# A change to a kernel

A Trainium2 kernel in raw Bass. Each change is traced through the code before it is run; then its result is given, and at the end why.

## The inputs

From the reference program:

~~~python
D_MODEL = 1024
BATCH = 1
SEQ = 512
DEPTH = 2
N_MIXERS = 2
ROPE_THETA = 500000.0
RMS_EPS = 1e-6
Q_BLOCK = 128
MLA_HEADS = 16
MLA_NOPE = 128
MLA_ROPE = 64
MLA_V = 128
MLA_QK = MLA_NOPE + MLA_ROPE
MLA_Q_LORA = 384
MLA_KV_LORA = 256
MLA_IN = MLA_Q_LORA + MLA_KV_LORA + MLA_ROPE + MLA_HEADS * MLA_V
NSA_HEADS = 16
NSA_GROUPS = 4
NSA_HPG = NSA_HEADS // NSA_GROUPS
NSA_DK = 96
NSA_DV = 64
NSA_ROT = NSA_DK // 4
CMP_LEN = 32
CMP_STRIDE = 16
SEL_LEN = 64
N_SELECT = 16
WINDOW = 512
NSA_Q_BLOCK = 64
SEL_FORCE = 1e4
NSA_SIZES = (NSA_HEADS * NSA_DK,
             NSA_GROUPS * NSA_DK, NSA_GROUPS * NSA_DV,
             NSA_GROUPS * NSA_DK, NSA_GROUPS * NSA_DV,
             NSA_GROUPS * NSA_DK, NSA_GROUPS * NSA_DV,
             3 * NSA_HEADS, NSA_HEADS * NSA_DV)
NSA_IN = sum(NSA_SIZES)
kernel_name = "hybrid_mla_nsa_gated_trunk"
_drawn_inputs = setup_inputs
def setup_inputs(seed: int = 0) -> dict:
    key = jax.random.key(seed)
    k = jax.random.split(key, 24)
    n_mla = (DEPTH + N_MIXERS - 1) // N_MIXERS
    n_nsa = (DEPTH + N_MIXERS - 2) // N_MIXERS
    def dense(kk, shape):
        return jax.random.normal(kk, shape, jnp.float32) * shape[-2] ** -0.5
    def gain(kk, shape):
        return 1.0 + 0.05 * jax.random.normal(kk, shape, jnp.float32)
    x = jax.random.normal(k[0], (BATCH, SEQ, D_MODEL), jnp.float32)
    offsets = jax.random.randint(k[1], (BATCH, 1), 0, 1024, dtype=jnp.int32)
    positions = offsets + jnp.arange(SEQ, dtype=jnp.int32)[None, :]
    return {
        "x": x,
        "positions": positions,
        "norm_g": gain(k[2], (DEPTH, D_MODEL)),
        "mla_w_in": dense(k[3], (n_mla, D_MODEL, MLA_IN)),
        "mla_g_cq": gain(k[4], (n_mla, MLA_Q_LORA)),
        "mla_w_uq": dense(k[5], (n_mla, MLA_Q_LORA, MLA_HEADS * MLA_QK)),
        "mla_g_ckv": gain(k[6], (n_mla, MLA_KV_LORA)),
        "mla_w_ukv": dense(k[7], (n_mla, MLA_KV_LORA, MLA_HEADS * (MLA_NOPE + MLA_V))),
        "mla_g_q": gain(k[8], (n_mla, MLA_QK)),
        "mla_g_k": gain(k[9], (n_mla, MLA_QK)),
        "mla_w_out": dense(k[10], (n_mla, MLA_HEADS * MLA_V, D_MODEL)),
        "nsa_w_in": dense(k[11], (n_nsa, D_MODEL, NSA_IN)),
        "nsa_g_q": gain(k[12], (n_nsa, NSA_DK)),
        "nsa_g_k": gain(k[13], (n_nsa, 3, NSA_DK)),
        "nsa_pe_k": 0.02 * jax.random.normal(k[14], (n_nsa, CMP_LEN, NSA_DK), jnp.float32),
        "nsa_w1_k": dense(k[15], (n_nsa, CMP_LEN * NSA_DK, NSA_DK)),
        "nsa_w2_k": dense(k[16], (n_nsa, NSA_DK, NSA_DK)),
        "nsa_pe_v": 0.02 * jax.random.normal(k[17], (n_nsa, CMP_LEN, NSA_DV), jnp.float32),
        "nsa_w1_v": dense(k[18], (n_nsa, CMP_LEN * NSA_DV, NSA_DV)),
        "nsa_w2_v": dense(k[19], (n_nsa, NSA_DV, NSA_DV)),
        "nsa_w_out": dense(k[20], (n_nsa, NSA_HEADS * NSA_DV, D_MODEL)),
    }
def setup_inputs(seed=0):
    import zlib
    import numpy as np
    out = dict(_drawn_inputs(seed))
    spreads = {}
    factors = {'norm_g': 3.798,
     'mla_g_cq': 8.0,
     'mla_g_ckv': 7.961,
     'mla_g_q': 8.0,
     'mla_g_k': 8.0,
     'nsa_g_q': 8.0,
     'nsa_g_k': 8.0,
     'nsa_pe_k': 8.0,
     'nsa_pe_v': 64.0}
    for name, (base, spread) in spreads.items():
        noise = np.random.default_rng([zlib.crc32(name.encode()), seed]).standard_normal(out[name].shape)
        drawn = base * np.exp(spread * noise) if base else spread * noise
        out[name] = __import__('jax').numpy.asarray(drawn.astype(out[name].dtype))
    for name, factor in factors.items():
        out[name] = (out[name] * factor).astype(out[name].dtype)
    return out
~~~

## The kernel

This version passes the check below. Parts that the changes do not touch are left out, as marked.

~~~python
from contextlib import ExitStack
import numpy as np
import concourse.bass as bass
from concourse import mybir
F32 = mybir.dt.float32
F32R = mybir.dt.float32r
BF16 = mybir.dt.bfloat16
I32 = mybir.dt.int32
ACT = mybir.ActivationFunctionType
ALU = mybir.AluOpType
AX = mybir.AxisListType
P = 128
SEQ, DM = 512, 1024
NT = SEQ // P
# ... lines 15 to 19 left out
H = 16
# ... lines 21 to 25 left out
ZZ = H * DV0
# ... lines 27 to 36 left out
QW = H * DK
# ... lines 38 to 43 left out
GW = 3 * H
Z1 = H * DV
# ... lines 46 to 70 left out
def trunk(nc, x, positions, inv_freq, norm_g, mla_w_in, mla_g_cq, mla_w_uq, mla_g_ckv, mla_w_ukv,
          mla_g_q, mla_g_k, mla_w_out, nsa_w_in, nsa_g_q, nsa_g_k, nsa_pe_k, nsa_w1_k, nsa_w2_k,
          nsa_pe_v, nsa_w1_v, nsa_w2_v, nsa_w_out, out):
    with ExitStack() as whole:
# ... lines 75 to 117 left out
        kT_lo = at_slab("kT_lo", 120, [DK, 2, G, SEQ], F32R)
        v_diag = at_slab("v_diag", 53, [P, G, NT, DV])
        kcT = at_slab("kcT", 57, [DK, 2, G, NC], F32R)
        with ExitStack() as layer:
            z_sb = at_slab("z_sb", 0, [P, NT, ZZ])
            with ExitStack() as ctx:
                place = lambda name, off, shape, dt=F32: nc.alloc_sbuf_tensor_at(name, shape, dt, offset=slab_at + 32 * KB + off)
                c_hi = place("c_hi", 0, [P, KQ + KKV, SEQ], F32R)
                c_lo = place("c_lo", 10 * KB, [P, KQ + KKV, SEQ], F32R)
                kpe_sb = place("kpe_sb", 20 * KB, [P, NT, ROPE])
                kpe_ms = place("kpe_ms", 21 * KB, [P, NT, 2])
                ms_x = place("ms_x", 21 * KB + 32, [P, NT])
                ms_c = place("ms_c", 21 * KB + 64, [P, NT, 2])
                negmax = place("negmax", 21 * KB + 128, [P, 2, NT])
                rowsum = place("rowsum", 21 * KB + 160, [P, 2, NT])
                rinv = place("rinv", 21 * KB + 192, [P, NT])
                ms_q = place("ms_q", 21 * KB + 224, [P, NT, 2])
                ms_k = place("ms_k", 21 * KB + 256, [P, NT])
                h_hi = place("h_hi", 22 * KB, [P, DM // P, SEQ], F32R)
                h_lo = place("h_lo", 38 * KB, [P, DM // P, SEQ], F32R)
                qn = place("qn", 22 * KB, [P, QRING, 2, WIDE])
                kv_sb = place("kv_sb", 38 * KB, [P, 4 * NT, WKV])
                c_sb = place("c_sb", 54 * KB, [P, NT, CC])
                junk_x = place("junk_x", 65 * KB, [P, DM])
                junk_c = place("junk_c", 69 * KB, [P, CQ])
                rot_pe = place("rot_pe", 71 * KB, [P, 4, NT, HALF0])
                pos_i = place("pos_i", 75 * KB, [P, NT + 1], I32)
                pos_f = place("pos_f", 75 * KB + 32, [P, NT + 1])
                freq = place("freq", 75 * KB + 64, [P, FREQS])
                ang = place("ang", 76 * KB, [P, (NT + 1) * FREQS])
                turns = place("turns", 77 * KB, [P, (NT + 1) * FREQS])
                red = place("red", 78 * KB, [P, (NT + 1) * FREQS])
                quarter = place("quarter", 79 * KB, [P, (NT + 1) * FREQS])
                g_rows = place("g_rows", 80 * KB, [32, P])
                warm = place("warm", 81 * KB, [P, P])
                zeros = place("zeros", 82 * KB, [P, NT * NC])
                HALF, NZ = CW // 2, ZZ // CW
                h_sum = [(place(f"h_sum_hi{n}", (80 + 8 * n) * KB, [P, KP, HALF], F32R),
                          place(f"h_sum_lo{n}", (84 + 8 * n) * KB, [P, KP, HALF], F32R)) for n in range(3)]
                h_part = [place(f"h_part{n}", (84 + 8 * n) * KB, [P, KP, HALF]) for n in range(3)]
                h_sum4 = place("h_sum4", 65 * KB, [P, KP, HALF])
                w_diff = place("w_diff", 76 * KB, [P, KP, HALF])
                wh_first = place("wh_first", 54 * KB, [P, KQ * WQ + KKV * WKV])
                qkT_hi = [place(f"qkT_hi{a}", (54 + 8 * a) * KB, [P, 4, SEQ], F32R) for a in range(2)]
                qkT_lo = [place(f"qkT_lo{a}", (70 + 8 * a) * KB, [P, 3, SEQ], F32R) for a in range(2)]
                kn = place("kn", 86 * KB, [P, QRING, WIDE])
                rot = place("rotq", 92 * KB, [P, 4, 2, HALF0])
                sq_junk = place("sq_junk", 93 * KB, [P, 2 * QK + NOPE])
                below = [place(f"below{a}", (76 + 8 * a) * KB, [P, SEQ]) for a in range(2)]
                prob = place("prob", 95 * KB, [P, 2, SEQ])
                probT = place("probT", 99 * KB, [P, 2, SEQ])
                pos_loaded, gains_loaded, rows_loaded, clear = (sem(n) for n in (
                    "pos_loaded", "gains_loaded", "rows_loaded", "clear"))
                x_in = [sem(f"x_in{t}") for t in range(NT)]
                made, g_turned, g_copied, x_turned, h_hi_made, h_lo_made = (sem(n) for n in (
                    "made", "g_turned", "g_copied", "x_turned", "h_hi_made", "h_lo_made"))
                table_ready, angle_step, x_squared, r_made = (sem(n) for n in (
                    "table_ready", "angle_step", "x_squared", "r_made"))
                a_landed = [sem(f"a_landed{s}") for s in range(2)]
                a_hi, a_lo, a_lo0, a_used, a_done, c_left = (sem(n) for n in (
                    "a_hi", "a_lo", "a_lo0", "a_used", "a_done", "cx_left"))
                c_squared, c_factor, c_turned, c_hi_made, c_lo_made = (sem(n) for n in (
                    "c_squared", "c_factor", "c_turned", "c_hi_made", "c_lo_made"))
                s_made, s_hi, s_lo = sem("s_made"), sem("s_hi"), sem("s_lo")
                t_made, z_hi, z_lo, z_used, z_copied, z_sum, dve_z = (sem(n) for n in (
                    "t_made", "z_hi", "z_lo", "z_used", "z_copied", "z_sum", "dve_z"))
                kpe_step, pool_a, tables_done = sem("kpe_step"), sem("pool_a"), sem("tables_done")
                head_w = lambda b: b[:, :, :].rearrange("p k c -> p (k c)")[:, 0:KQ * WQ + KKV * WKV]
                wh_hi, wh_lo = [head_w(b) for b in w_hi], [head_w(b) for b in w_lo]
                wh_raw = lambda p: (wh_first, head_w(w_raw[0]), head_w(w_raw[1]))[min(p, 2)]
                score_bank, pt_bank, o_bank = [bank[0], bank[1]], bank[2], bank[3]
                x_bank = [bank[6], bank[7]]
                wq_landed, wq_hi_made, wq_ready = sem("wq_landed"), sem("wq_hi_made"), sem("wq_ready")
                wk_landed, wk_hi_made, wk_ready = sem("wk_landed"), sem("wk_hi_made"), sem("wk_ready")
                q_done, q_squares, q_factors, q_scaled, q_rotated = (sem(n) for n in (
                    "q_done", "q_squares", "q_factors", "q_scaled", "q_rotated"))
                kv_done, k_squares, kv_out, k_factors, k_scaled, k_rotated = (sem(n) for n in (
                    "kv_done", "k_squares", "kv_out", "k_factors", "k_scaled", "k_rotated"))
                x_free = sem("x_free")
                x_done, x_hi = sem("x_done"), sem("x_hi")
# ... lines 198 to 204 stand in the diff
                kv_of = lambda m: bank[1] if m < 2 * NT and m % 2 else bank[5]
                k_tile = lambda s: s - KV0 if 0 <= s - KV0 < SLOTS0 else None
                x_tile = lambda s: s - T0 if 0 <= s - T0 < SLOTS0 else None
                q_weights = lambda s: (s + 12) // 8 if (s + 12) % 8 == 0 and (s + 12) // 8 < H // 2 else None
                k_weights = lambda s: (s + 10) // 4 if (s + 10) % 4 == 0 and (s + 10) // 4 < H else None
                wq_of = lambda w, k: w[:, k * WQ:(k + 1) * WQ]
                wkv_of = lambda w, k: w[:, KQ * WQ + k * WKV:KQ * WQ + (k + 1) * WKV]
                chunks = [(0, CC // 2), (CC // 2, CC // 2)] + [(CC + c * CW, CW) for c in range(ZZ // CW)]
                NCC = 2
                NB = 7 * NZ
                LATENT_AT = (8, 11, 13, 15, 17)
                at_raw = lambda r, c: w_raw[r][:, :, c * HALF:(c + 1) * HALF]
                in_ring = lambda ring, i: ring[i % 4 // 2][:, :, i % 2 * HALF:(i % 2 + 1) * HALF]
                w_block = [at_raw(0, 0), at_raw(0, 0), w_diff[:, :, :], at_raw(0, 1), at_raw(1, 0), at_raw(1, 1),
                           w_diff[:, :, :]]
                is_diff = lambda b: b in (1, 2, 3, 6)
                diffs = lambda i: 4 * (i // 7) + (0, 1, 2, 3, 3, 3, 4)[i % 7]
                h_half = lambda k, t: (h_hi[:, k * KP:(k + 1) * KP, t * HALF:(t + 1) * HALF],
                                       h_lo[:, k * KP:(k + 1) * KP, t * HALF:(t + 1) * HALF])
                h_block = [h_half(0, 0), h_sum[0], h_sum[1], h_sum[2], h_half(1, 0), h_half(0, 1), h_half(1, 1)]
                z_bank = lambda i: bank[i % 4 if i < NB - 2 else (3, 2)[i - NB + 2]]
                bank_user = lambda i: i - 4 if i < NB - 2 else i - (3, 5)[i - NB + 2]
                Z_STEPS = 7
                two = lambda b: b[:, :].rearrange("p (t c) -> p t c", t=2)
                def z_at(q, t, c):
                    return z_sb[:, 2 * t:2 * t + 2, q * CW + c * HALF:q * CW + (c + 1) * HALF]
                w_rows = mla_w_in[0].rearrange("(k p) c -> p k c", p=P)
                row = lambda ap: ap.rearrange("(a d) -> a d", a=1)
                o_hi = at_slab("o_hi", 86, [P, ZZ // P, SEQ], F32R)
                o_lo = at_slab("o_lo", 54, [P, ZZ // P, SEQ], F32R)
                h1_hi = at_slab("h1_hi", 0, [P, DM // P, SEQ], F32R)
                h1_lo = at_slab("h1_lo", 16, [P, DM // P, SEQ], F32R)
                sq = [at_slab(f"sq1_{b}", 58 + 1.5 * b, [P, G * DK]) for b in range(3)]
                rot1 = [at_slab(f"rot1_{b}", 62.5 + 0.75 * b, [P, 4, G, HALF1]) for b in range(2)]
                kcvc = at_slab("kcvc", 88, [P, NT, CVW])
                SLOTS = (G * SEQ + LCMP) // STRIDE
                ctv = at_slab("ctv", 64, [DV, STRIDE, SLOTS])
                PER = SEQ // STRIDE
                by_phase = lambda rows: rows.rearrange("d (m s) -> d s m", s=STRIDE)
                w1k = at_slab("w1k", 104, [DK, LCMP, DK])
                w1v = at_slab("w1v", 116, [DV, LCMP, DV])
                ctk = at_slab("ctk", 124, [DK, STRIDE, SLOTS])
                w2k, w2v = at_slab("w2k", 98.25, [DK, DK]), at_slab("w2v", 98.75, [DV, DV])
                pek, pev = at_slab("pek", 99, [LCMP, DK]), at_slab("pev", 99.5, [LCMP, DV])
                biask, biasv = at_slab("biask", 99.875, [DK, 1]), at_slab("biasv", 99.9375, [DV, 1])
                hidk, hidv = at_slab("hidk", 100, [DK, G, NC]), at_slab("hidv", 100.5, [DV, G, NC])
                vcmp, kcmp = at_slab("vcmp", 101, [NC, G, DV]), at_slab("kcmp", 102, [P, DK])
                mean = at_slab("mean1", 136, [P, 3 * NT * 2 + 1, G])
                ms_r = at_slab("ms_r", 136.5, [P, NT])
                junk_x1 = at_slab("junk_x1", 130, [P, DM])
                item, KCMP = [], 8
                for b, c0 in ((1, KS), (2, KW)):
                    for t in range(NT):
                        item.append((kvr[:, t, c0:c0 + G * DK], gk1[:, b, :], t, G))
                item.append((kcmp[:, :], gk1[:, 0, :], NT, 1))
                for g in range(G):
                    for t in range(NT):
                        item.append((qs[:, t, g * G * DK:(g + 1) * G * DK], gq1[:, :], t, G))
                m_landed = [sem(f"m_landed{b}") for b in range(2)]
                m_hi, m_lo, m_done, x1_left, n_left = (sem(n) for n in ("m_hi", "m_lo", "m_done", "x1_left", "n_left"))
                o_turned, o_hi_made, o_lo_made = sem("o_turned"), sem("o_hi_made"), sem("o_lo_made")
                x1_turned, h1_hi_made, h1_lo_made, x1_squared, r1_made = (sem(n) for n in (
                    "x1_turned", "h1_hi_made", "h1_lo_made", "x1_squared", "r1_made"))
                small_in, w1k_in, w1v_in, spread = sem("small_in"), sem("w1k_in"), sem("w1v_in"), sem("spread")
                pe_turned, pe_copied, kc_turned, kc_copied, vc_turned, vc_copied = (sem(n) for n in (
                    "pe_turned", "pe_copied", "kc_turned", "kc_copied", "vc_turned", "vc_copied"))
                hidk_done, hidv_done, bias_copied, hidden, cmp_done, cmp_out, cleared = (sem(n) for n in (
                    "hidk_done", "hidv_done", "bias_copied", "hidden", "cmp_done", "cmp_out", "cleared"))
                squared1, averaged1, factor1, scaled1, multiplied1, normed1 = (sem(n) for n in (
                    "squared1", "averaged1", "factor1", "scaled1", "multiplied1", "normed1"))
                kt_turned, kt_hi, kt_lo, gate_act, pool_m = (sem(n) for n in (
                    "kt_turned", "kt_hi", "kt_lo", "gate_act", "pool_m"))
                OUT_PIECES, OUT_J = 8, 4
                KV_CHUNKS, KV_W = 4, (2 * CVW + CVW + GW) // 4
                mid = [(mla_w_out[0], j * KP, c * CW, CW) for c in range(2) for j in range(OUT_J)]
                in_cols = ([(QW + c * KV_W, KV_W) for c in range(KV_CHUNKS)] + [(c * CW, CW) for c in range(QW // CW)]
                           + [(QW + KV_CHUNKS * KV_W + c * CW, CW) for c in range(Z1 // CW)])
                mid += [(nsa_w_in[0], j * KP, c0, width) for c0, width in in_cols for j in range(2)]
                NM, NIN = len(mid), len(in_cols)
                def sparse_attention():
# ... lines 285 to 339 left out
                    def tensor(pe):
# ... lines 341 to 416 left out
                        def compressed_scores(n):
                            a = n % 2
                            pe.wait_ge(q_lo, min(n + 2, H))
# ... lines 420 to 464 left out
                        def out_products():
                            for c in range(OC):
                                for j in range(2):
                                    pe.wait_ge(w_lo_made, 2 * c + j + 1)
                                    for t in range(NT):
                                        if c == 0 and j == 0 and t == NT - 1:
                                            pe.wait_ge(o_left, 2 * H - 1)
                                        if c == 1 and j == 0 and t == 0:
                                            pe.wait_ge(o_left, 2 * H)
                                            pe.wait_ge(cv_left, H)
# ... lines 475 to 484 left out
                        def attend():
                            turn_max(0)
                            for n in range(H):
                                more = n + 1 < H
# ... lines 489 to 529 left out
                    def scalar(act):
# ... lines 531 to 553 left out
                        def attend():
                            max_row(0)
                            for n in range(H):
                                exponential(n, 0)
                                exponential(n, 1)
                                if n + 1 < H:
                                    high(n + 1)
                                for u in range(2, U):
                                    if n + 1 == H and u == U - 1:
# ... lines 563 to 567 left out
                                if n + 1 < H:
# ... lines 569 to 576 left out
                    def gpsimd(pool):
# ... lines 578 to 583 left out
                        for n in range(H):
# ... lines 585 to 594 left out
                    def vector(dve):
# ... lines 596 to 662 left out
                        for n in range(H):
                            more = n + 1 < H
# ... lines 665 to 700 left out
                def _(sp):
# ... lines 702 to 762 left out
                    def mid_piece(g):
# ... lines 764 to 767 left out
                        if g == 1:
                            sp.wait_ge(wq_ready, H // 2)
                            sp.wait_ge(wk_ready, H)
# ... lines 771 to 776 left out
                    for s in range(KV0, SLOTS0):
# ... lines 778 to 800 left out
                def slots(step, first=KV0):
                    for s in range(first, SLOTS0 + 2):
                        step(s)
                @block.tensor
                def _(pe):
# ... lines 806 to 917 left out
                    def turn(m):
# ... lines 919 to 921 left out
                        pe.wait_ge(k_rotated, m + 1)
# ... lines 923 to 966 left out
                    def step(s):
                        if 0 <= s < SLOTS0:
# ... lines 969 to 973 left out
                        if s >= SLOTS0 - 2:
                            turn_o(s - SLOTS0 + 2)
                        if 2 <= s:
                            values(s - 2)
                        if 1 <= s <= SLOTS0:
# ... lines 979 to 981 left out
                    def turn_o(k):
                        if k == 0:
                            pe.wait_ge(q_scaled, H // 2 * NT)
                            pe.wait_ge(kv_out, SLOTS0)
# ... lines 986 to 1007 left out
                    def out_products():
                        for g in range(OUT_J):
                            pe.wait_ge(m_lo, g + 1)
                            for k in range(KP):
                                kt = g * KP + k
                                pe.wait_ge(o_lo_made, kt + 1)
                                for t in range(NT):
                                    if kt == 0 and t == NT - 1:
                                        pe.wait_ge(o_free, 4 * H + 1)
# ... lines 1017 to 1133 left out
                    slots(step, KV0 + 1)
# ... lines 1135 to 1138 left out
                def _(act):
# ... lines 1140 to 1175 left out
                        elif b == 0:
                            act.wait_ge(a_landed[0], 16 * (NCC + q + 1))
                        else:
                            act.wait_ge(a_landed[1], 16 * (NCC + q + 1))
                        nc.scalar.activation(in_ring(w_hi, i), w_block[b], ACT.Copy).then_inc(z_hi, 1)
                    def z_copy(q):
                        act.wait_ge(z_used, 7 * q + 1)
                        nc.scalar.activation(z_at(q, 0, 0), two(z_bank(7 * q)), ACT.Copy).then_inc(z_copied, 1)
                    def silu_z(q, t, c, step):
                        act.wait_ge(z_sum, Z_STEPS * q + step)
                        for u in range(2):
                            at = z_at(q, t, c)[:, u, :]
                            nc.scalar.activation(at, at, ACT.Silu, scale=ms_x[:, 2 * t + u:2 * t + u + 1])
                    def z_leave(p):
                        q, b = p // 7, p % 7
                        if b == 3:
                            silu_z(q, 1, 1, 3)
                        if b == 4:
                            silu_z(q, 0, 0, 5)
                        if b == 5:
                            silu_z(q, 0, 1, 6)
                        if b == 6:
                            silu_z(q, 1, 0, 7)
                    def c_square(j):
                        t, s = j // 3, j % 3
                        act.wait_ge(c_left, NT + t + 1)
                        if j:
                            act.wait_ge(c_squared, j)
                        c0, width, over, total = ((0, CQ, CQ, ms_c[:, t, 0:1]), (CQ, CKV, CKV, ms_c[:, t, 1:2]),
                                                  (CQ + CKV, ROPE, QK, kpe_ms[:, t, 1:2]))[s]
                        nc.scalar.activation(junk_c[:, 0:width], c_sb[:, t, c0:c0 + width], ACT.Square,
                                             scale=float(over) ** -0.5, accum_out=total).then_inc(c_squared, 1)
                    hi(0)
                    act.wait_ge(g_copied, 1)
                    for k in range(DM // P):
                        act.wait_ge(x_turned, k + 1)
                        nc.scalar.activation(h_hi[:, k, :], bank[k][:, :], ACT.Copy, scale=g_x[0][:, k:k + 1]
                                             ).then_inc(h_hi_made, 1)
                    hi(1)
                    for t in range(NT):
                        nc.scalar.activation(junk_x[:, :], x_sb[:, t, :], ACT.Square, scale=float(DM) ** -0.5,
                                             accum_out=ms_x[:, t:t + 1]).then_inc(x_squared, 1)
                        act.wait_ge(x_squared, t + 1)
                    act.wait_ge(table_ready, 1)
                    nc.scalar.activation(tsin[:, :, :].rearrange("p t f -> p (t f)"), red[:, :], ACT.Sin)
                    nc.scalar.activation(tcos[:, :, :].rearrange("p t f -> p (t f)"), quarter[:, :],
                                         ACT.Sin).then_inc(tables_done, 1)
                    hi(2)
                    hi(3)
                    sum_hi(0)
                    sum_hi(1)
                    block_hi(0)
                    sum_hi(2)
                    block_hi(1)
                    act.wait_ge(r_made, 1)
                    def split_q(p):
                        act.wait_ge(wq_landed, 16 * p + 16)
                        if p < 2:
                            act.wait_ge(z_used, NB - 2 + 2 * p)
                        if p > 1:
                            act.wait_ge(q_done, NT * (p - 1))
                        nc.scalar.activation(wh_hi[p % 2][:, 0:KQ * WQ], wh_raw(p)[:, 0:KQ * WQ], ACT.Copy).then_inc(wq_hi_made, 1)
                    def split_kv(n):
                        act.wait_ge(wk_landed, 16 * n + 16)
                        if n < 2:
                            act.wait_ge(z_used, NB - 2 + 2 * n)
                        if n > 1:
                            act.wait_ge(kv_done, NT * (n - 1))
                        nc.scalar.activation(wh_hi[n % 2][:, KQ * WQ:], wh_raw(n)[:, KQ * WQ:], ACT.Copy).then_inc(wk_hi_made, 1)
                    def q_stats(m):
                        act.wait_ge(q_done, m + 1)
                        if m:
                            act.wait_ge(q_squares, m)
                        for c in range(2):
                            last = nc.scalar.activation(sq_junk[:, c * QK:(c + 1) * QK], q_of(m)[:, c * QK:(c + 1) * QK], ACT.Square,
                                                        scale=float(QK) ** -0.5, accum_out=ms_q[:, m % NT, c:c + 1])
                        last.then_inc(q_squares, 1)
                    def kv_stats(m):
                        act.wait_ge(kv_done, m + 1)
                        if m:
                            act.wait_ge(k_squares, m)
                        if m >= NT:
                            act.wait_ge(k_scaled, m - NT + 1)
                        nc.scalar.activation(sq_junk[:, 2 * QK:], kv_of(m)[:, 0:NOPE], ACT.Square,
                                             scale=float(QK) ** -0.5, accum_out=ms_k[:, m % NT:m % NT + 1]).then_inc(k_squares, 1)
                        if m == 0:
                            act.wait_ge(c_factor, 1)
                        nc.scalar.activation(kv_sb[:, m % (4 * NT), :], kv_of(m)[:, 0:WKV], ACT.Copy,
                                             scale=ms_c[:, m % NT, 1:2]).then_inc(kv_out, 1)
                    def high(m):
                        act.wait_ge(x_done, m + 1)
                        t = m % NT
                        nc.scalar.activation(qkT_hi[m // NT % 2][:, :, t * P:(t + 1) * P],
                                             x_bank[m % 2][:, :].rearrange("p (a t) -> p a t", a=4),
                                             ACT.Copy).then_inc(x_hi, 1)
                    def exponential(s):
                        act.wait_ge(max_done, s + 1)
                        a, i = s // NT % 2, s % NT
                        keys = (i + 1) * P
                        nc.scalar.activation(prob[:, i % 2, 0:keys], below[i % 2][:, 0:keys], ACT.Exp, scale=-1.0,
                                             bias=negmax[:, a, i:i + 1], accum_out=rowsum[:, a, i:i + 1]
                                             ).then_inc(exp_done, 1)
                    def probs_out(s):
                        act.wait_ge(t_done, s + 1)
                        i = s % NT
                        nc.scalar.activation(probT[:, i % 2, 0:(i + 1) * P], pt_bank[:, 0:(i + 1) * P],
                                             ACT.Copy).then_inc(pt_ready, 1)
                    def step(s):
                        if q_tile(s - 1):
                            q_stats(q_tile(s - 1))
                        if x_tile(s) is not None:
                            high(x_tile(s))
                        if k_tile(s):
                            kv_stats(k_tile(s))
                        if (q_weights(s) or 0) > 1:
                            split_q(q_weights(s))
                        if (k_weights(s) or 0) > 1:
                            split_kv(k_weights(s))
                        if 1 <= s <= SLOTS0 and s % NT != 3:
                            probs_out(s - 1)
                        if 0 <= s < SLOTS0:
                            exponential(s)
                        if s == 0:
                            z_leave(NB - 1)
                        if s == SLOTS0 - 7:
                            mid_high(0)
                        if s == SLOTS0 - 3:
                            mid_high(1)
                        if s >= SLOTS0 - 1:
                            o_high(s - SLOTS0 + 1)
                    def mid_high(g):
                        act.wait_ge(m_landed[g % 2], 16 * (g // 2 + 1))
                        if g < 2:
                            act.wait_ge(kv_done, NT * (H - 1 + g))
                            act.wait_ge(q_done, NT * (H // 2 - 1 + g))
                        else:
                            act.wait_ge(m_done, NT * (g - 1))
                        width = mid[g][3]
                        nc.scalar.activation(w_hi[g % 2][:, :, 0:width], w_raw[g % 2][:, :, 0:width],
                                             ACT.Copy).then_inc(m_hi, 1)
                    def o_high(k):
                        act.wait_ge(o_turned, k + 1)
                        nc.scalar.activation(o_hi[:, k, :], bank[4 + k % 4][:, :], ACT.Copy).then_inc(o_hi_made, 1)
                    def x1_high(k):
                        act.wait_ge(x1_turned, k + 1)
                        nc.scalar.activation(h1_hi[:, k, :], bank[4 + k % 4][:, :], ACT.Copy,
                                             scale=g_x[1][:, k:k + 1]).then_inc(h1_hi_made, 1)
                    def x1_square(t):
                        act.wait_ge(x1_left, NT + t + 1)
                        nc.scalar.activation(junk_x1[:, :], x_sb[:, t, :], ACT.Square, scale=float(DM) ** -0.5,
                                             accum_out=ms_r[:, t:t + 1]).then_inc(x1_squared, 1)
                        act.wait_ge(x1_squared, t + 1)
                    def leave(c, t):
                        act.wait_ge(m_done, NT * (OUT_PIECES + 2 * c + 1) + t + 1)
                        width, r = in_cols[c][1], ms_r[:, t:t + 1]
                        flat = lambda dst, d0, s0, s1: (dst[:, t, d0:d0 + s1 - s0], bank[t][:, s0:s1])
                        def spaced(d0, s0):
                            return (kvr[:, t, d0:d0 + G * DV1].rearrange("p (g d) -> p g d", g=G)[:, :, 0:DV],
                                    bank[t][:, s0:s0 + G * DV].rearrange("p (g d) -> p g d", g=G))
                        k0, k1 = 2 * KV_W - CVW, 3 * KV_W - CVW
                        s_end, w_start = G * DK - k0, G * (DK + DV) - k0
                        w_end = G * (2 * DK + DV) - k1
                        parts = {0: [flat(kcvc, 0, 0, KV_W)],
                                 1: [flat(kcvc, KV_W, 0, CVW - KV_W), flat(kvr, 0, CVW - KV_W, KV_W)],
                                 2: [flat(kvr, k0, 0, s_end), spaced(VS, s_end), flat(kvr, KW, w_start, KV_W)],
                                 3: [flat(kvr, KW + KV_W - w_start, 0, w_end), spaced(VW, w_end),
# ... lines 1342 to 1452 left out
                def _(pool):
# ... lines 1454 to 1496 left out
                    def k_factor(m):
# ... lines 1498 to 1503 left out
                        nc.gpsimd.tensor_tensor(kn[:, m % QRING, 0:2 * ROPE].rearrange("p (c d) -> p c d", c=2),
                                                kpe_sb[:, t:t + 1, :].to_broadcast([P, 2, ROPE]),
                                                at.unsqueeze(1).to_broadcast([P, 2, ROPE]), ALU.mult).then_inc(k_rotated, 1)
# ... lines 1507 to 1568 left out
                def _(dve):
# ... lines 1570 to 1795 left out
                    def step(s):
                        if 0 <= s < SLOTS0:
# ... lines 1798 to 1802 left out
                        if 1 <= s <= SLOTS0 and s % NT == 3:
                            probs_out(s - 1)
                        if s == T0:
# ... lines 1806 to 1816 left out
                        if s >= SLOTS0 - 1:
                            o_low(s - SLOTS0 + 1)
# ... lines 1819 to 1953 left out
~~~

## The check

Each version is built for the chip and then run in the instruction-level simulator with its race detector on. The run must end, and the outputs must be finite and agree with the reference within bounds. A version can fail by a data race, a semaphore race, a deadlock, NaN or inf, wrong values, a read of memory that it has not written, or a refusal by the build. The simulator fills memory that was never written with NaN and refuses most reads of bytes that still belong to an earlier tile.

## Change 1, to the kernel above

~~~diff
--- before.py
+++ after.py
@@ -198,7 +198,7 @@
                 s_done, max_done, exp_done = sem("s_done"), sem("max_done"), sem("exp_done")
                 t_done, pt_ready, pv_done, o_free = sem("t_done"), sem("pt_ready"), sem("pv_done"), sem("o_free")
                 dve_sem, pool_sem = sem("dve_o_mla"), sem("pool_o_mla")
-                SLOTS0, KV0, T0 = H * NT, -8, -4
+                SLOTS0, KV0, T0 = H * NT, -8, -3
                 q_at = {KV0 + m if m < NT else 2 * m - 10: m for m in range(H // 2 * NT)}
                 q_tile = q_at.get
                 q_of = lambda m: bank[(4, 0, 3, 2)[m]] if m < NT else bank[4]
~~~

### Trace

1. The diff has one hunk with one altered constant: `T0` goes from -4 to -3, while `SLOTS0 = 64` and `KV0 = -8` stay. `T0` enters `x_tile = lambda s: s - T0 ...` and a vector-queue test, `if s == T0:`. The objects touched are the slots in which tiles go through `x_bank` (banks 6 and 7), `qn`, `kn`, `qkT_hi` and `qkT_lo`, and semaphores `x_done`, `x_hi`, `x_free`. No shape or address moves.

2. Range. Before, tile m was turned in slot m-4; now in slot m-3. First: slot -3 gives tile 0. Middle: slot 27 gives tile 30. Last: slot 60 gives tile 63, and slot 61 gives 64, refused by `< SLOTS0`. Loops start at -8 or -7 and reach 65, so all 64 tiles are still visited once. Every total of `x_done` and `x_hi` is unchanged.

3. Does a score need a tile that is not yet turned? The exponential of slot s reads `keys = (i + 1) * P` with head s // 4, so its score needs tiles 4(s // 4) to s. Slot 0 needs tile 0, turned in slot -3. Slot 3 needs tile 3, turned in slot 0. Slot 63 needs tile 63, turned in slot 60. The lead shrinks from four slots to three and never reaches zero. On the scalar queue `high(x_tile(s))` also stands before `exponential(s)`. No circular wait arises here.

4. Are the turn's inputs ready? Key tile m is at slot m-8 and turned at m-3, five slots later; `pe.wait_ge(k_rotated, m + 1)` holds by count. Query tile 4p+i is produced at 8p+2i-10 for p ≥ 1. Its first turn is 8p+i-3. With i = 3 that is 8p-4 against 8p. The move adds slack.

5. Later turning keeps ring entries alive longer. Could a producer wait on a turn that lies behind its own consumer? `QRING` and `WIDE` are defined in omitted lines. A printed bound exists: `kn` starts at 86 KB and `rot` at 92 KB. The key entry has `2 * ROPE` = 128 columns plus 128 nope columns, and the turned bank has four groups of 128 for query and key, which points to 256 columns. Then 6144 / 1024 = 6 entries fit. `qn` with six takes 12288 bytes within its 16 KB.

6. With six entries, key tile m replaces m-6. Tile m is produced in slot m-8; m-6 is now turned in slot m-9, one slot earlier. Query tile 4p+i is last used for head 2p+1 at slot 8p+4+i-3 = 8p+i+1. Its replacement is produced at 8p+2i+2. For i = 0 that is 8p+2 against 8p+1; for i = 3, 8p+8 against 8p+4. First replacement: tile 6 at slot 2, tile 0 last used as x tile 4 at slot 1. No cycle. With five entries the margin would be negative by one slot for i = 0; whether that blocks cannot be settled, because the vector lines are left out.

7. Double buffer `qkT_hi[m // NT % 2]`: tile 4n overwrites head n-2, whose last score is in slot 4(n-2)+3 = 4n-5. The write comes in slot 4n-3, formerly 4n-4. Later is safer. The same applies to earlier users of those bytes, such as `wh_first` and `c_sb`.

8. Start-up banks. Turns use banks 6 and 7; `q_of` uses 4, 0, 3, 2 and `kv_of` 1 and 5; z uses 0 to 3. Moving the turns puts no new pair in one bank.

9. The end. `turn_o` begins in slot 62 and takes banks 4 + k % 4. Bank 6 comes at k = 2 in slot 64, bank 7 in slot 65. Tiles 62 and 63 leave those banks after slots 59 and 60, and the scores of slots 62 and 63 need both split halves, so their readers finish first. `o_lo` chunk 0 lies over `qn` (slab 54 KB = place 22 KB). `o_low(0)` runs in slot 63 behind a `turn_o`, issued after the last turn in slot 60; the Trainium skill's TensorE page says matmuls complete in program order. `o_hi` chunk 0 overlays `qkT_hi[0]`, while last head 15 uses `qkT_hi[1]`, chunks 4 to 7.

10. `mid_high(0)` at slot 57 waits on `kv_done` 60 and `q_done` 28. Neither product's slot depends on `T0`.

11. The vector block under `if s == T0:` moves together with the first x tile, so its order to that tile is kept. Its body is left out. Visible late consumers, such as `z_leave(NB - 1)` at s == 0 waiting for `z_sum`, still lie three slots later.

12. No fault follows from the printed lines. The riskiest access is the query ring rewrite after the later last read; six entries leave one slot at its tightest point (slot 8p+2 against 8p+1). The forecast is a pass, with a remaining risk of deadlock from the omitted vector block or a smaller ring.

Verdict before the run: it passes the check (chance of passing: 80 in 100).

### Result

The version failed with a data race.

~~~text
RaceCondition: Single-core race (core 0)
WRITE(ms_k_67) without proper synchronization with prior op READ(ms_k_67) which is Pool instruction #26, but this WRITE is only synchronized with Pool instructions through #25.
Prior Instruction I-9005 :  PL TensorTensor wait:S[k_factors]>=1 out=[dt.float32@kn_102_set:[[1536, 128], [1, 128]]] in=[dt.float32@kpe_sb_59_set:[[256, 128], [0, 2], [1, 64]], dt.float32@ms_k_67_set:[[4, 128], [0, 2], [0, 64]]] op=AluOpType.mult  update:S[k_rotated]++1
Current Instruction I-7490 : ACT Activation wait:S[k_scaled]>=1 out=[dt.float32@sq_junk_104_set+384:[[512, 128], [1, 128]], dt.float32@ms_k_67_set:[[4, 128], [1, 1]]] in=[dt.float32@bank5_set:[[512, 128], [1, 128]], 0, 0.07216878364870322, 0] func=ActivationFunctionType.Square  update:S[k_squares]++1
~~~

## Trying a fix

The message names two accesses to `ms_k`: the Pool `mult` in `k_factor` (I-9005, #26, `k_rotated` +1) reads a factor, and the ACT `Square` in `kv_stats` (I-7490) overwrites it. That write waits for `k_scaled` >= 1, so m = 4, the column of tile 0; Pool is known only through #25. `kv_stats(m)` runs in slot m - 8. With `T0 = -4`, `high(m - 4)` stood before it in that slot, and its `x_done` came from a turn that waits for `k_rotated` >= m - 3. With `T0 = -3` that slot turns only m - 5, whose count is one short; in slot -4 nothing is turned. The repair must order the write after the rotation of tile m - NT. A direct wait in `kv_stats` does so and keeps the new turn slot. In the query path, `q_stats(4p + i)` at 8p + 2i - 9 still follows `high` of the column's previous tile at 8p + i - 11.

~~~diff
--- before.py
+++ after.py
@@ -1257,4 +1257,5 @@
                         if m >= NT:
                             act.wait_ge(k_scaled, m - NT + 1)
+                            act.wait_ge(k_rotated, m - NT + 1)
                         nc.scalar.activation(sq_junk[:, 2 * QK:], kv_of(m)[:, 0:NOPE], ACT.Square,
                                              scale=float(QK) ** -0.5, accum_out=ms_k[:, m % NT:m % NT + 1]).then_inc(k_squares, 1)
~~~

The `Square` of tile m now starts only after the Pool product of tile m - 4, the last read shown of that `ms_k` column, while the `k_scaled` wait stays. The awaited rotation belongs to a tile produced four slots earlier, so a circular wait is unlikely, and the turn formerly required the same count. The remaining risk is another order in left-out vector or Pool lines that also rested on the earlier turn, such as reuse of `kn`, `qn` or `rot`. Chance of passing: 77 in 100.

The patched version passed the check.

The pass confirms that the Pool read was unordered and that one added wait orders it; the patched version was not run on a chip. The patch cures the fault and keeps `T0 = -3`.

## Why change 1 failed

A wait on one reader of a ring column does not by itself cover another reader on a different engine; the rewrite must be ordered after both, by a direct wait or through a chain of waits and queue order. For the reported write, before the change, the Pool reader was covered only at second hand, through a turn that had itself waited for `k_rotated`: by scalar queue order behind a `high` that waited for that turn, and by the `kv_done` wait on a product that the tensor queue issues behind the same turn. A chip would be exposed too. The Trainium skill's architecture page calls unsynced access by independent engines a real hazard, and a late Pool read would take tile 4's raw sum as tile 0's factor.

The trace in hindsight. Step 4 is true for the turn's inputs but stopped too early. It quoted `pe.wait_ge(k_rotated, m + 1)` only as an input wait of the turn and closed with "The move adds slack." It did not ask which writers relied on the turn having happened. Steps 5 to 7 asked that of `qn`, `kn` and `qkT_hi`, but no step visited the four-column `ms_k`. Step 12 was therefore wrong to forecast a pass and to call the query ring the riskiest access, and the risk it left open was a deadlock, not a race.

The printed code shows most of it. That `at` in `k_factor` is the `ms_k` column rests on the message, since its assignment is not printed; the per-tile factor role of `ms_k` made it the natural question.

The six-entry estimate of step 5 holds: the message gives `kn` a row of 1536 elements, 6 × 256. The slot arithmetic of steps 3, 6, 7 and 9 recounts correctly.

To carry over. When a pipeline stage is moved by a slot, list the waits that other rings get only through that stage on the same queue, and recompute for each small ring whether every reader, on every engine, is still covered before the column is rewritten.
